# A change to a kernel

A Trainium2 kernel in raw Bass. Each change is traced through the code before it is run; then its result is given, and at the end why.

## The inputs

From the reference program:

~~~python
D_MODEL = 1024
BATCH = 1
SEQ = 256
DEPTH = 4
CHUNK = 64
N_MIXERS = 3
HEAD_DIM = 64
N_HEADS = D_MODEL // HEAD_DIM
D_FF = -(-8 * D_MODEL // (3 * 256)) * 256
RMS_EPS = 1e-6
ROPE_THETA = 10000.0
RW_DECAY_LORA = max(32, int(round(1.8 * D_MODEL ** 0.5 / 32)) * 32)
RW_AAA_LORA = max(32, int(round(1.8 * D_MODEL ** 0.5 / 32)) * 32)
RW_MV_LORA = max(32, int(round(1.3 * D_MODEL ** 0.5 / 32)) * 32)
RW_GATE_LORA = max(32, int(round(0.6 * D_MODEL ** 0.8 / 32)) * 32)
RW_GN_EPS = HEAD_DIM * 1e-5
SB_QBLOCK = 128
DS_TOPK_MAX = 256
DS_IDX_HEADS = 8
DS_IDX_DIM = 64
DS_QBLOCK = CHUNK
DS_IN_WIDTH = 3 * D_MODEL + DS_IDX_HEADS * DS_IDX_DIM + DS_IDX_DIM + DS_IDX_HEADS
N_RWKV = (DEPTH + 2) // 3
N_SB = (DEPTH + 1) // 3
N_DSA = DEPTH // 3
DEPTH_2 = 2
GRID_W = 64
CTX_LEN = 256
EPS = 1e-6
N_MOD = 9
D_FF_2 = 2816
CONV_A_W = 256
CONV_A_K = 3
SGU_W = 256
SGU_GROUPS = 4
SGU_GROUP_W = SGU_W // SGU_GROUPS
CHUNK_2 = 128
DA_HEADS = 4
DA_HEAD_DIM = 64
CONF_W = 256
def setup_inputs(seed=0):
    out = dict(first_inputs(seed))
    for name, value in second_inputs(seed + 1).items():
        if name != "x":
            out[name + "_2"] = value
    return out
def setup_inputs(seed=0):
    import zlib
    import numpy as np
    out = dict(_drawn_inputs(seed))
    spreads = {}
    factors = {'norm_mix': 3.098,
     'norm_ffn': 3.861,
     'rw_w1': 8.0,
     'rw_w2': 8.0,
     'rw_a0': 3.478,
     'rw_v0': 8.0,
     'rw_v1': 3.573,
     'rw_v2': 3.525,
     'rw_k_k': 5.325,
     'rw_k_a': 3.224,
     'rw_ln_w': 7.197,
     'rw_ln_b': 7.513,
     'ds_q_norm': 8.0,
     'ds_k_norm': 8.0,
     'norm_g_2': 4.588,
     'sgu_b_2': 56.1,
     'lam_p_2': 3.077,
     'subln_g_2': 200.0,
     'conf_db_2': 64.0,
     'conf_ln_g_2': 200.0,
     'conf_ln_b_2': 200.0,
     'final_g_2': 23.686}
    for name, (base, spread) in spreads.items():
        noise = np.random.default_rng([zlib.crc32(name.encode()), seed]).standard_normal(out[name].shape)
        drawn = base * np.exp(spread * noise) if base else spread * noise
        out[name] = jnp.asarray(drawn.astype(out[name].dtype))
    for name, factor in factors.items():
        out[name] = (out[name] * factor).astype(out[name].dtype)
    return out
~~~

## The kernel

This version passes the check below. Parts that the changes do not touch are left out, as marked.

~~~python
from contextlib import ExitStack, contextmanager
import numpy as np
import concourse.bass as bass
import concourse.mybir as mybir
F32 = mybir.dt.float32
F32R = mybir.dt.float32r
ACT = mybir.ActivationFunctionType
ALU = mybir.AluOpType
AX_X = mybir.AxisListType.X
P = 128
S = 256
TT = S // P
D = 1024
C = D // P
# ... lines 15 to 21 left out
L_W, L_A, L_G, L_V = 64, 64, 160, 32
# ... lines 23 to 26 left out
DECAY = float(np.exp(np.float64(-0.5)))
# ... lines 28 to 30 left out
RING = 4
KPAN = 8
D2 = 2
N_MOD = 9
# ... lines 35 to 53 left out
    def at(self, eng, sem):
        return self.seen.get((sem, name_of(eng)), 0)
    def start(self, eng, sem, value):
        self.seen[sem, name_of(eng)] = value
    def after(self, eng, sem, n=1):
        have = self.at(eng, sem) + n
        self.start(eng, sem, have)
        if (sem, name_of(eng)) in self.turns:
            i, per = self.turns[sem, name_of(eng)]
            assert have > 0
            return i * per + have
        return have if have > 0 else None
# ... lines 66 to 72 left out
        for sem, k in per.items():
# ... lines 74 to 93 left out
    return Projection(name, C, [(w, 0, 0, 1, 0, operand)], by_chunk=True)
def pair(name, w_a, col_a, kc_a, w_b, col_b, kc_b, n_out, operand_a, operand_b):
    return Projection(name, n_out // P, [(w_a, col_a, 0, kc_a, 0, operand_a), (w_b, col_b, 0, kc_b, 1, operand_b)])
def constants():
# ... lines 98 to 100 left out
    parts = {}
# ... lines 102 to 139 left out
    at, cols, n = {}, [], 0
    for name, a in parts.items():
        a = np.asarray(a, np.float32)
        at[name] = (n, a.shape[1])
# ... lines 144 to 147 left out
    rows, at, n = [], {}, 0
# ... lines 149 to 151 left out
        at[name] = n
# ... lines 153 to 156 left out
    rows, at, n = [], {}, 0
    for name, k in (("conv_a_w_2", CA_K * D2), ("conf_dw_2", CF_K * D2), ("conf_db_2", D2),
                    ("conf_ln_g_2", D2), ("conf_ln_b_2", D2)):
        at[name] = n
# ... lines 161 to 163 left out
def build(nc, a, out, CONST_AT):
    VEC_ROWS, VAT, NV = vector_rows()
    VEC2_ROWS, V2AT, NV2 = vector_rows_256()
    ADA_N = 512
    ADA_ROWS = D // RING
    ADA_GROUPS = N_MOD * D // ADA_N
    ADA_FIRST = ADA_GROUPS - 4 * NCH
    ADA_SETS = 3
    with ExitStack() as ctx:
        place = [-(-nc.sbuf_base // 64) * 64]
        def sb(name, cols, dt=F32, at=None):
            off = place[0] if at is None else at
            t = nc.alloc_sbuf_tensor_at(name, [P, cols], dt, offset=off)
            if at is None:
                place[0] += -(-cols * 4 // 64) * 64
            return t
        def sem(name):
            return ctx.enter_context(nc.semaphore(name))
        def v3(t, n=S):
            return t[:, :].rearrange("p (c t) -> p c t", t=n)
        SLOT = KPAN * P
        AW = S + 64
# ... lines 186 to 192 left out
        a_at = place[0]
        AH, AL = sb("AH", C * AW, F32R), sb("AL", C * S, F32R)
        VEC = sb("VEC", C * AW, at=a_at)
# ... lines 196 to 207 left out
        W = []
# ... lines 209 to 216 left out
        VF = sb("VF", C * S)
        l_at = place[0]
# ... lines 219 to 225 left out
        def const(name):
            o, n = CONST_AT[name]
            return cst[:, o:o + n]
        VEC_v, VEC2_v = v3(VEC, AW)[:, :, AW - NV:AW], v3(VEC2, NV2)
        def vec(name, row, c):
            return VEC_v[:, c, VAT[name] + row:VAT[name] + row + 1]
        def vec_b(name, row):
            return VEC_v[:, :, VAT[name] + row:VAT[name] + row + 1].to_broadcast([P, C, S])
        counts = Counts()
        after, repeat = counts.after, counts.repeat
        const_landed = sem("const_landed")
        rows_landed = sem("rows_landed")
        x_rows_landed = sem("x_rows_landed")
        rows2_landed = sem("rows2_landed")
        const_rest_landed = sem("const_rest_landed")
# ... lines 241 to 246 stand in the diff
        ada_landed = [sem(f"ada_landed{i}") for i in range((ADA_SETS - 1) * RING)]
        hi_ready = sem("hi_ready")
        lo_ready = sem("lo_ready")
        panels_done = sem("panels_done")
        bank_free = sem("bank_free")
# ... lines 252 to 266 left out
        dve_step = sem("dve_step")
        act_step = sem("act_step")
        out_landed = sem("out_landed")
        head_in = sem("head_in")
        head_sums = sem("head_sums")
        head_taken = sem("head_taken")
        root_ready = sem("root_ready")
        lora_in = sem("lora_in")
        lora_mid = sem("lora_mid")
        lora_act = sem("lora_act")
        lora_out = sem("lora_out")
        lora_taken = sem("lora_taken")
# ... lines 279 to 282 left out
        exp_ready = sem("exp_ready")
# ... lines 284 to 364 left out
        for layer in range(DEPTH):
# ... lines 366 to 414 left out
        def steps_of(eng, g, per, step, peel=False, last_straight=False):
            full = g.steps // g.body
            first = 1 if peel or any(counts.at(eng, x) < 0 for x in per) else 0
# ... lines 418 to 429 left out
        def load_panel(sp, g, s, slot, k=0):
# ... lines 431 to 434 left out
            src = w[k0 * P:(k0 + nk) * P, bass.ds(s * g.width + col, g.width)].rearrange("(c p) m -> p c m", p=P)
# ... lines 436 to 444 left out
        def sp_direct(sp, name):
# ... lines 446 to 449 left out
            for rnd in range(ADA_GROUPS):
                if rnd == 1:
                    sp.wait_ge(panels_done, before)
                for j in range(RING):
# ... lines 454 to 459 left out
                    src = w[quarter * ADA_ROWS:(quarter + 1) * ADA_ROWS, group * ADA_N:(group + 1) * ADA_N]
# ... lines 461 to 492 left out
        def act_panels(act, name, work=None, by_hand=False, then=None):
            g = G[name]
            x_next, own = NORM_AFTER.get(name, (None, False))
            split_for = SPLIT_AFTER.get(name)
            at = order.index(g)
            following = order[at + 1] if at + 1 < len(order) else None
            def step(s, j):
                for k in range(g.pps):
                    act.wait_ge(panels_done, after(act, panels_done))
                    if work:
                        work(s, j, k)
                    q = j * g.pps + k + RING
                    if isinstance(s, int) and s * g.pps + k + RING >= g.n_panels:
                        if following and not following.direct:
                            act_round(act, following, s * g.pps + k + RING - g.n_panels)
                    else:
                        act_round(act, g, q)
                    if then:
                        then(s, j, k)
                if split_for:
                    if s > 0:
                        act.wait_ge(bank_free, g.t0 + s)
                    act_high_parts(act, split_for, chunks_until(FFN[split_for].after_own, s))
                if x_next is not None and isinstance(s, int):
                    if own and s > squared[0]:
                        act.wait_ge(bank_free, g.t0 + s)
                    act_squares(act, x_next, s if own else min(C, squared[0] + 2))
            if by_hand:
                return lambda s: step(s, s % g.body)
            n = g.body * g.pps
            per = {panels_done: n, **{r: 16 * n // RING for r in raw_landed}}
            if work:
                per |= work.per
            if then:
                per |= then.per
            steps_of(act, g, per, step, peel=then is not None, last_straight=True)
# ... lines 529 to 594 left out
        def pe_panels(pe, name, fills=1, by_hand=False, chunked=False, chunk_ready=operand_ready, after_first=None):
# ... lines 596 to 603 left out
            def tokens_step(s, j):
                for k, (_, _, k0, nk, _, (oh, ol)) in enumerate(g.panels):
                    slot = (g.p0 + j * g.pps + k) % RING
                    pe.wait_ge(lo_ready, after(pe, lo_ready))
                    for tt in range(TT):
                        if k == 0:
                            free_bank()
                        ps = bank[(g.t0 + j * g.tiles + tt) % RING][:, 0:g.width]
# ... lines 612 to 618 left out
            def step(s, j):
# ... lines 620 to 622 left out
                for k, (_, _, k0, nk, tile, (oh, ol)) in enumerate(g.panels):
                    slot = (g.p0 + j * g.pps + k) % RING
                    ps = bank[(g.t0 + j * g.tiles + tile) % RING]
# ... lines 626 to 645 left out
        def dve_tiles(dve, name, take, per=None, by_hand=False):
            g = G[name]
            def step(s, j):
                dve.wait_ge(panels_done, after(dve, panels_done, g.pps))
                take(s, j, [bank[(g.t0 + j * g.tiles + t) % RING] for t in range(g.tiles)])
            if by_hand:
                return lambda s: step(s, s % g.body)
            steps_of(dve, g, {panels_done: g.body * g.pps, **{k: v * g.body for k, v in (per or {}).items()}}, step)
            dve.wait_ge(bank_free, tiles_of(name))
        def take_copy(dve, dst, scale=None):
            def take(s, j, banks):
                o = dst[:, bass.ds(s * S, S)]
                if scale is None:
                    dve.tensor_copy(o, banks[0][:, 0:S]).then_inc(bank_free, 1)
                else:
                    dve.tensor_scalar(o, banks[0][:, 0:S], scale, None, ALU.mult).then_inc(bank_free, 1)
            return take
# ... lines 663 to 676 left out
        def split(dve, src, dst=None):
            hi, lo = dst or A
            n = src.shape[1] // S
            src = src[:, :].rearrange("p (c t) -> p c t", t=S)
            dve.tensor_copy(hi[:, 0:n], src).then_inc(dve_step, 1)
            dve.wait_ge(dve_step, after(dve, dve_step))
            dve.tensor_tensor(lo[:, 0:n], src, hi[:, 0:n], ALU.subtract).then_inc(operand_ready, 1)
            dve.wait_ge(operand_ready, after(dve, operand_ready))
        def act_norm(act, x, h=None, shift=None):
# ... lines 686 to 688 left out
            act.activation(STD[:, :], bank[4][:, 0:S], ACT.Sqrt, bias=eps[:, 0:1], scale=1.0 / D).then_inc(std_ready, 1)
            if h is None:
                return
            for c in range(C):
                o, i = AH_v[:, c, 0:S], h[:, c * S:(c + 1) * S]
                act.wait_ge(h_ready, after(act, h_ready))
                if shift:
                    act.activation(o, i, ACT.Identity, bias=shift(c)).then_inc(hi_part, 1)
                else:
                    act.activation(o, i, ACT.Copy).then_inc(hi_part, 1)
# ... lines 699 to 730 left out
        def tiles_of(name):
            return G[name].t0 + G[name].n_tiles
# ... lines 733 to 738 left out
        def act_ffn(act, name):
# ... lines 740 to 742 left out
            def gate(s, j, k):
                if k == 0 and isinstance(s, int) and s == 0:
                    act.wait_ge(sums_ready, after(act, sums_ready))
                    act.activation(STD[:, :], bank[4][:, 0:S], ACT.Sqrt, bias=eps[:, 0:1], scale=1.0 / D).then_inc(std_ready, 1)
# ... lines 747 to 763 left out
        def pe_ffn_down(pe, name, by_hand=False):
            return pe_panels(pe, f"{name}.down", chunked=True, chunk_ready=hidden_ready, by_hand=by_hand)
        def dve_ffn(dve, name):
# ... lines 767 to 775 left out
            def step(s, j):
# ... lines 777 to 783 left out
                if f.shift is not None:
                    dve.tensor_reduce(offset[:, 2:3], banks[1][:, S:S + 2], AX_X, ALU.add)
# ... lines 786 to 790 left out
                else:
                    op = dve.scalar_tensor_tensor(hidden, up, offset[:, 2:3], silu[b][:, :], ALU.add, ALU.mult)
# ... lines 793 to 796 left out
                dve.wait_ge(dve_step, after(dve, dve_step))
                dve.tensor_tensor(HL[:, o], hidden, HH[:, o], ALU.subtract).then_inc(hidden_ready, 1)
                dve.wait_ge(hidden_ready, after(dve, hidden_ready))
# ... lines 800 to 807 stand in the diff
                if c % 2 or c == chunks - 1:
                    mm.then_inc(head_sums, 1)
        def dve_heads(dve, take, chunks=C, first=4):
            for c in range(0, chunks, 2):
                dve.wait_ge(head_sums, after(dve, head_sums))
                n = min(2, chunks - c) * S
                op = take(slice(c * S, c * S + n), bank[first + c // 2][:, 0:n])
            return op
        def act_inverse_root(act, t):
            act.activation(t, t, ACT.Ln).then_inc(act_step, 1)
# ... lines 818 to 824 stand in the diff
        Q4 = 512
        N_, GBQ, GCP, GCQ = (CTX[:, k * Q4:(k + 1) * Q4] for k in range(4))
        L_, VT, BT, CT = (W[7][:, k * Q4:(k + 1) * Q4] for k in range(4))
        work = [sb(f"scan{k}", Q4, at=l_at + k * Q4 * 4) for k in range(7)]
        IY, IX, IT, LOFF, RHS, SOL, STATE = (t[:, :] for t in work)
        KK_MIN = 1e-24
        HALF = [slice(h * Q4 // 2, (h + 1) * Q4 // 2) for h in range(2)]
        INV_BANKS = [(bank[0], bank[1], bank[2]), (bank[3], bank[4], bank[6])]
        OUT_BANKS, STATE_BANKS = (bank[5], bank[4]), (bank[2], bank[6])
        ADA_BANK = bank[7]
# ... lines 835 to 841 stand in the diff
        def lora_parts(layer):
            parts = [("w", RW_XB, lw1, L_W), ("a", RW_XB, la1, L_A)]
            if layer:
                parts.append(("v", RW_XA, lv1, L_V))
            return parts + [("g", RW_XB, lg1, L_G)]
        def sp_lora(sp, j):
# ... lines 848 to 853 left out
            sp.dma_start(lgv2[0:32, :], a["rw_g2"][j][P:L_G, :]).then_inc(lora_landed, 16)
            if j:
                sp.dma_start(lv1[:, :].rearrange("p (c m) -> p c m", m=L_V),
# ... lines 857 to 862 stand in the diff
                pe.wait_ge(lora_taken, after(pe, lora_taken, 4))
            base = {"w": 0, "a": 64, "v": 32, "g": 0}[name]
            m = min(n, P)
            w3 = w1[:, :].rearrange("p (c m) -> p c m", m=n)
            for c in range(C):
                mm = pe.matmul(bank[4][base:base + m, 0:S], w3[:, c, 0:m], x[:, c * S:(c + 1) * S],
                               start=c == 0, stop=c == C - 1)
            if n > P:
                for c in range(C):
# ... lines 872 to 878 stand in the diff
                o, cols = bank[4 + t % 4][:, 0:S], slice(t * P, (t + 1) * P)
                if name == "w":
                    mm = pe.matmul(o, lwa2[0:64, cols], lora_wa[0:64, :], start=True, stop=True)
                elif name == "a":
                    mm = pe.matmul(o, lwa2[64:128, cols], lora_wa[64:128, :], start=True, stop=True)
                elif name == "v":
                    mm = pe.matmul(o, lgv2[32:64, cols], lora_gv[32:64, :], start=True, stop=True)
                else:
                    pe.matmul(o, lg2[:, cols], lora_g[:, :], start=True, stop=False)
# ... lines 888 to 893 stand in the diff
                op = act.activation(lora_wa[0:64, :], bank[4][0:64, 0:S], ACT.Tanh)
            elif name == "a":
                op = act.activation(lora_wa[64:128, :], bank[4][64:128, 0:S], ACT.Copy)
            elif name == "v":
                op = act.activation(lora_gv[32:64, :], bank[4][32:64, 0:S], ACT.Copy)
            else:
# ... lines 900 to 905 stand in the diff
                o, i = dst[:, t * S:(t + 1) * S], bank[4 + t % 4][:, 0:S]
                if name == "g":
                    op = act.activation(o, i, ACT.Copy)
                else:
                    b = vec("rw_v0", 0, t) if name == "v" else vec(f"rw_{name}0", j, t)
                    op = act.activation(o, i, ACT.Sigmoid, bias=b)
                op.then_inc(lora_taken, 1)
# ... lines 913 to 918 left out
        def act_entry(act, layer):
            if layer:
# ... lines 921 to 923 left out
                act.activation(STD[:, :], bank[4][:, 0:S], ACT.Sqrt, bias=eps[:, 0:1], scale=1.0 / D).then_inc(std_ready, 1)
            tile = act_panels(act, f"rw{layer}.r", by_hand=True)
            def high(c):
                act.wait_ge(mixed_ready, after(act, mixed_ready))
                act.activation(AH_v[:, c, 0:S], rw_mixed(c), ACT.Copy).then_inc(hi_part, 1)
            for c in range(C):
# ... lines 930 to 932 left out
                act.activation(RW_H[:, c * S:(c + 1) * S], rw_h(c), ACT.Copy).then_inc(h_copied, 1)
# ... lines 934 to 940 left out
        def pe_entry(pe, layer):
# ... lines 942 to 948 left out
            for k in range(C):
# ... lines 950 to 952 left out
                for t in range(C):
                    ps = bank[t // 2][:, (t % 2) * S:(t % 2 + 1) * S]
# ... lines 955 to 959 left out
        def dve_entry(dve, layer):
# ... lines 961 to 970 left out
            for i in range(C + 2):
# ... lines 972 to 976 left out
                if 1 <= i <= C:
# ... lines 978 to 980 left out
                    dve.tensor_tensor(RW_D[:, o + 1:o + S], rw_h(c)[:, 0:S - 1], RW_H[:, o + 1:o + S],
                                      ALU.subtract).then_inc(dve_step, 1)
# ... lines 983 to 985 left out
                    dve.scalar_tensor_tensor(rw_mixed(c), RW_D[:, o:o + S], vec("rw_mix", 2 * layer, c), rw_h(c),
                                             ALU.mult, ALU.add).then_inc(mixed_ready, 1)
                if i >= 2:
                    c = i - 2
                    dve.wait_ge(hi_part, after(dve, hi_part))
                    dve.tensor_tensor(AL_v[:, c, :], rw_mixed(c), AH_v[:, c, 0:S], ALU.subtract).then_inc(operand_ready, 1)
            dve.wait_ge(mixed_ready, after(dve, mixed_ready, 2))
            dve.wait_ge(operand_ready, after(dve, operand_ready, 2))
        def dve_take_r(dve, layer):
            dve.wait_ge(panels_done, after(dve, panels_done, C))
            for b in range(RING):
                dve.tensor_copy(RW_R[:, b * 2 * S:(b + 1) * 2 * S], bank[b][:, :]).then_inc(bank_free, 2)
            dve.wait_ge(bank_free, tiles_of(f"rw{layer}.r"))
        def act_rwkv(act, layer):
            j = layer // 3
            parts = lora_parts(layer)
            act_entry(act, layer)
            if layer == 0:
                act_cond(act)
# ... lines 1005 to 1020 stand in the diff
                    act.activation(t, bank[5 + k % 2][:, :], ACT.Copy).then_inc(turned_taken, 1)
                act.wait_ge(rhs_ready, after(act, rhs_ready))
                act.activation(RHS, bank[3][:, :], ACT.Copy).then_inc(rhs_taken, 1)
                for lv in range(1, 6):
                    for h, banks in zip(HALF, INV_BANKS):
                        act.wait_ge(inv_half, after(act, inv_half))
                        act.activation(IT[:, h], banks[0][:, h], ACT.Copy).then_inc(inv_half_taken, 1)
                act_ada_rows(act, ADA_BANK, 4)
                for h, banks in zip(HALF, INV_BANKS):
                    act.wait_ge(sol_ready, after(act, sol_ready))
                    act.activation(SOL[:, h], banks[0][:, h], ACT.Copy, scale=-1.0).then_inc(sol_taken, 1)
                act_ada_place(act, layer // 3, ADA_BANK, ADA_FIRST + 4 * ch, 4)
            out_panels = G[f"rw{layer}.out"]
            for slot in range(RING):
                counts.start(act, raw_landed[slot], 16 * out_panels.p0 // RING)
                act_round(act, out_panels, slot)
            act.wait_ge(head_taken, after(act, head_taken))
            act_inverse_root(act, RW_Y[:, :])
            act_panels(act, f"rw{layer}.out")
        def pe_ada_half(pe, rnd, half, ps):
            for j in range(RING):
                group, quarter = ada_panel_of(rnd, j)
                row = group if group < ADA_FIRST else (group - ADA_FIRST) % RING
# ... lines 1044 to 1057 left out
        def act_ada_rows(act, ps, groups):
            act.wait_ge(direct_used, after(act, direct_used, RING * groups))
            act.activation(ada_tok[0:32 * groups, :], ps[0:32 * groups, :], ACT.Copy).then_inc(ada_rows, 1)
# ... lines 1061 to 1067 left out
        def pe_ada_start(pe, layer):
            for slot in range(RING):
                counts.start(pe, raw_landed[slot], 16 * G[f"ada{layer // 3}"].p0 // RING)
            pe.wait_ge(bank_free, tiles_of(f"rw{layer}.v"))
# ... lines 1072 to 1075 left out
        def pe_scan(pe, layer):
            V = rw_values(layer)
# ... lines 1078 to 1158 left out
        def pe_rwkv(pe, layer):
            parts = lora_parts(layer)
            pe_entry(pe, layer)
            if layer == 0:
                pe_small_tables(pe)
            pe.wait_ge(lora_landed, after(pe, lora_landed, 16 * (9 if layer else 7)))
# ... lines 1165 to 1179 stand in the diff
            pe_panels(pe, f"rw{layer}.out")
        def dve_scan(dve, layer):
            def masked(dst, src, mask):
                return dve.tensor_tensor(dst.rearrange("p (c t) -> p c t", t=DH), src.rearrange("p (c t) -> p c t", t=DH),
                                         const(mask).unsqueeze(1).to_broadcast([P, dst.shape[1] // DH, DH]), ALU.mult)
            def eye_minus(t):
                v = t.rearrange("p (c t) -> p c t", t=DH)
                return dve.scalar_tensor_tensor(v, v, -1.0, const("eye64").unsqueeze(1).to_broadcast([P, C, DH]),
                                                ALU.mult, ALU.add)
            wend = WEND[:, :].rearrange("p (c n) -> p c n", n=NCH)
            for ch in range(NCH):
# ... lines 1191 to 1212 left out
                for k, h in enumerate(HALF):
                    dve.wait_ge(chunk_out, after(dve, chunk_out))
                    cs = slice(k * C // 2, (k + 1) * C // 2)
# ... lines 1216 to 1219 left out
                    src = STATE_BANKS[k][:, h]
                    if ch:
                        dve.tensor_tensor(STATE[:, h], STATE[:, h], src, ALU.add).then_inc(dve_step, 1)
                        dve.wait_ge(dve_step, after(dve, dve_step))
                        src = STATE[:, h]
                    dve.tensor_tensor(STATE[:, h].rearrange("p (c t) -> p c t", t=DH), src.rearrange("p (c t) -> p c t", t=DH),
                                      wend[:, cs, ch:ch + 1].to_broadcast([P, C // 2, DH]), ALU.mult).then_inc(state_ready, 1)
                    dve.wait_ge(state_ready, after(dve, state_ready))
            y.then_inc(head_in, 1)
            dve.wait_ge(head_in, after(dve, head_in))
        def dve_rwkv(dve, layer):
            j = layer // 3
            V = rw_values(layer)
            dve_entry(dve, layer)
            def mixed(k, dst):
                for c in range(C):
                    cs = slice(c * S, (c + 1) * S)
# ... lines 1237 to 1239 left out
            mixed(3, RW_XB).then_inc(lora_in, 1)
            dve.wait_ge(lora_in, after(dve, lora_in))
            mixed(1, RW_XA).then_inc(dve_step, 1)
# ... lines 1243 to 1246 left out
            split(dve, RW_XA)
            dve.wait_ge(lora_mid, after(dve, lora_mid))
            mixed(4, RW_XB).then_inc(lora_in, 1)
            dve.wait_ge(lora_in, after(dve, lora_in))
            op = mixed(2, RW_XA)
            if layer:
                op.then_inc(lora_in, 1)
                dve.wait_ge(lora_in, after(dve, lora_in))
            else:
                op.then_inc(dve_step, 1)
                dve.wait_ge(dve_step, after(dve, dve_step))
# ... lines 1258 to 1305 stand in the diff
            dve.tensor_copy(WEND[:, :].unsqueeze(2), g64[1][:, :, CHUNK - 1:CHUNK])
            dve.tensor_tensor(RW_Q[:, :], RW_R[:, :], RW_CUM[:, :], ALU.mult)
            dve.wait_ge(exp_ready, after(dve, exp_ready))
            dve.tensor_tensor(RW_C[:, :], RW_K[:, :], RW_XB[:, :], ALU.mult)
            dve.tensor_tensor(b[:, :], b[:, :], RW_XB[:, :], ALU.mult).then_inc(scan_in, 1)
            dve.wait_ge(scan_in, after(dve, scan_in))
            dve_scan(dve, layer)
            y, yc = RW_Y, RW_P
            dve_heads(dve, lambda s, ps: dve.scalar_tensor_tensor(
                yc[:, s], ps, -1.0 / DH, y[:, s], ALU.mult, ALU.add)).then_inc(dve_step, 1)
            dve.wait_ge(dve_step, after(dve, dve_step))
            dve.tensor_tensor(b[:, :], yc[:, :], yc[:, :], ALU.mult).then_inc(head_in, 1)
            dve.wait_ge(head_in, after(dve, head_in))
            dve_heads(dve, lambda s, ps: dve.tensor_scalar(y[:, s], ps, 1.0 / DH, GN_EPS, ALU.mult, ALU.add)).then_inc(head_taken, 1)
            dve.wait_ge(head_taken, after(dve, head_taken))
# ... lines 1321 to 1323 left out
            dve.wait_ge(lora_taken, after(dve, lora_taken, 8))
            for c in range(C):
                cs = slice(c * S, (c + 1) * S)
                op = dve.scalar_tensor_tensor(yc[:, cs], yc[:, cs], vec("rw_ln_w", j, c), RW_BONUS[:, cs], ALU.mult, ALU.add)
            op.then_inc(dve_step, 1)
            dve.wait_ge(dve_step, after(dve, dve_step))
            for c in range(C):
                cs = slice(c * S, (c + 1) * S)
# ... lines 1332 to 1341 left out
        SB_N = SB_AT[TT]
# ... lines 1343 to 1347 left out
        SB_BANK = (4, 5, 2, 3)
        def head_rows(hd):
            return slice(DH * (hd % 2), DH * (hd % 2) + DH), hd // 2
        def pe_sb(pe):
# ... lines 1352 to 1354 left out
            pe.wait_ge(bank_free, tiles_of("sb.v"))
# ... lines 1356 to 1404 left out
        def act_sb(act):
# ... lines 1406 to 1409 left out
            def softplus(pair_):
# ... lines 1411 to 1413 left out
                for hd in pair_:
                    act.wait_ge(act_step, after(act, act_step))
                    act.activation(SB_SP[hd % 4], SB_SP[hd % 4], ACT.Exp, scale=-1.0).then_inc(act_step, 1)
                for hd in pair_:
                    act.wait_ge(act_step, after(act, act_step))
                    act.activation(SB_SP[hd % 4], SB_SP[hd % 4], ACT.Ln, bias=1.0).then_inc(exps_ready, 1)
            softplus(pairs[0])
            for g, pair_ in enumerate(pairs):
                if g + 1 < len(pairs):
                    softplus(pairs[g + 1])
                for hd in pair_:
                    act.wait_ge(logit_ready, after(act, logit_ready))
                    act.activation(SB_LOG[hd % 8], SB_LOG[hd % 8], ACT.Exp).then_inc(att_raw, 1)
# ... lines 1427 to 1429 left out
        def dve_sb(dve, layer):
# ... lines 1431 to 1434 left out
            def masked(hd):
                b = hd % 4
                dve.wait_ge(exps_ready, after(dve, exps_ready))
                ps = bank[SB_BANK[b]][:, 0:SB_N]
# ... lines 1439 to 1769 left out
        def sp_setup(sp):
            sp.dma_start(cst[:, 0:IDENT], a["const"][:, 0:IDENT]).then_inc(const_landed, 16)
# ... lines 1772 to 1784 left out
        def sp_const_rest(sp):
            sp.dma_start(cst[:, IDENT:], a["const"][:, IDENT:]).then_inc(const_rest_landed, 16)
        N_TABLES = len(VEC2_ROWS) + 7
        def pe_turn_in(pe, src, quarters=((0, 0), (1, 1), (2, 2), (3, 3))):
# ... lines 1789 to 1806 left out
        def pe_small_tables(pe):
# ... lines 1808 to 1810 left out
            pe.transpose(bank[5][:, 2 * NV2:2 * NV2 + 12], ROWS3[0:12, :], const("ident")[0:12, 0:12]).then_inc(vec_turned, 1)
# ... lines 1812 to 1818 left out
        def dve_setup(dve):
# ... lines 1820 to 1833 left out
            dve.tensor_copy(VEC_v, bank[6][:, 0:C * NV].rearrange("p (c n) -> p c n", n=NV)).then_inc(vec_ready, 1)
# ... lines 1835 to 1840 left out
        def act_setup(act):
# ... lines 1842 to 1848 left out
            act.activation(X_SUMS, X_SUMS, ACT.Sqrt, bias=eps[:, 0:1], scale=1.0 / D).then_inc(std_ready, 1)
        def pe_turn_out(pe, src):
            pe.wait_ge(turn_in, after(pe, turn_in))
            for k in range(4):
                tt, half = k // 2, k % 2
                for q in range(4):
                    c = half * 4 + q
                    mm = pe.transpose(bank[k][:, q * P:(q + 1) * P], src[:, c * S + tt * P:c * S + (tt + 1) * P], const("ident"))
# ... lines 1857 to 1865 left out
                sp.dma_start(out[0, tt * P:(tt + 1) * P, :], OUTROWS[:, tt * D:(tt + 1) * D]).then_inc(out_landed, 16)
            sp.wait_ge(out_landed, after(sp, out_landed, 16 * TT))
        STREAM = {"x": X, "c": CTX}
# ... lines 1869 to 1875 stand in the diff
            for n, name in enumerate(("c_2", "c_ctx_2")):
                op = act.activation(cond[:, :].rearrange("p (c n) -> p c n", n=32)[:, :, n:n + 1],
                                    VEC_v[:, :, VAT[name]:VAT[name] + 1], ACT.Silu)
            op.then_inc(cond_ready, 1)
        def act_lambda(act):
            act.wait_ge(lam_sums, after(act, lam_sums))
            act.activation(LAM[:, 0:2], bank[6][:, 0:2], ACT.Exp).then_inc(lam_exp, 1)
        def pe_lambda(pe):
            pe.wait_ge(lam_in, after(pe, lam_in))
            pe.matmul(bank[6][:, 0:2], const("headones"), LAM[:, 2:4], start=True, stop=True).then_inc(lam_sums, 1)
        def dve_lambda_in(dve, l):
            v = VEC3[:, 2 + 4 * l:6 + 4 * l].rearrange("p (a b) -> p a b", b=2)
            dve.tensor_tensor(LAM[:, 2:4], v[:, :, 0], v[:, :, 1], ALU.mult).then_inc(lam_in, 1)
            dve.wait_ge(lam_in, after(dve, lam_in))
        def dve_lambda_out(dve, l):
            dve.wait_ge(lam_exp, after(dve, lam_exp))
            dve.tensor_tensor(LAM[:, 4:5], LAM[:, 1:2], LAM[:, 0:1], ALU.subtract).then_inc(dve_step, 1)
            dve.wait_ge(dve_step, after(dve, dve_step))
            dve.tensor_scalar(LAM[:, 5:6], LAM[:, 4:5], -lam_init[l], None, ALU.add).then_inc(dve_step, 1)
            dve.wait_ge(dve_step, after(dve, dve_step))
        def dve_modulation(dve, l):
            dve.wait_ge(ada_ready, (1 + NCH) * (l + 1))
            b4 = both[l][:, :].rearrange("p (n c s) -> p n c s", c=C, s=2)
            row = VAT["b_ada_2"] + l * N_MOD
            bias = VEC_v[:, :, row:row + N_MOD].rearrange("p c n -> p n c")
            for k, s in enumerate("xc"):
                m = MOD[l, s]
                dve.tensor_tensor(m.rearrange("p (n c) -> p n c", c=C), b4[:, :, :, k], bias, ALU.add).then_inc(dve_step, 1)
                dve.wait_ge(dve_step, after(dve, dve_step))
                for n in range(3):
                    g = VAT["norm_g_2"] + 3 * l + n
                    dve.scalar_tensor_tensor(
                        GAIN[l, s][:, n * C:(n + 1) * C], m[:, (3 * n + 1) * C:(3 * n + 2) * C], 1.0,
                        VEC_v[:, :, g], ALU.add, ALU.mult).then_inc(dve_step, 1)
# ... lines 1910 to 1922 left out
        for layer in range(DEPTH):
# ... lines 1924 to 1992 left out
        def pe_total(pe, src, chunks=2):
# ... lines 1994 to 2022 left out
        def pe_diff(pe, s):
            parts = keys_of(s)
# ... lines 2025 to 2052 left out
        def act_diff(act, s):
            nk = S * len(keys_of(s))
            def powers(u):
                b = u % 2
                act.wait_ge(da_max, after(act, da_max))
                for m in range(2):
                    op = act.activation(DP[b][m][:, 0:nk], bank[4 + m][:, 0:nk], ACT.Exp, scale=DA_D ** -0.5,
                                        bias=da_top[:, 4 * b + m:4 * b + m + 1],
# ... lines 2061 to 2533 left out
    table, at = constants()
# ... lines 2535 to 2542 left out
~~~

## The check

Each version is built for the chip and then run in the instruction-level simulator with its race detector on. The run must end, and the outputs must be finite and agree with the reference within bounds. A version can fail by a data race, a semaphore race, a deadlock, NaN or inf, wrong values, a read of memory that it has not written, or a refusal by the build. The simulator fills memory that was never written with NaN and refuses most reads of bytes that still belong to an earlier tile.

## Change 1, to the kernel above

~~~diff
--- before.py
+++ after.py
@@ -241,6 +241,9 @@
         diag_ready = sem("diag_ready")
         rstd_ready = sem("rstd_ready")
         h_copied = sem("h_copied")
+        keys_ready = sem("keys_ready")
+        blend_ready = sem("blend_ready")
+        bonus_ready = sem("bonus_ready")
         mixed_ready = sem("mixed_ready")
         lora_landed = sem("lora_landed")
         raw_landed = [sem(f"raw_landed{i}") for i in range(RING)]
@@ -800,8 +803,8 @@
             counts.start(dve, bank_free, g.t0)
             steps_of(dve, g, {panels_done: 4, gate_ready: 0, silu_ready: 2, bank_free: 4, dve_step: 4, hidden_ready: 2}, step)
             dve.wait_ge(bank_free, tiles_of(f"{name}.up"))
-        def pe_heads(pe, mat, src, chunks=C, first=4):
-            pe.wait_ge(head_in, after(pe, head_in))
+        def pe_heads(pe, mat, src, chunks=C, first=4, ready=head_in):
+            pe.wait_ge(ready, after(pe, ready))
             for c in range(chunks):
                 mm = pe.matmul(bank[first + c // 2][:, (c % 2) * S:(c % 2 + 1) * S], mat, src[:, c * S:(c + 1) * S],
                                start=True, stop=True)
@@ -818,7 +821,9 @@
             act.wait_ge(act_step, after(act, act_step))
             act.activation(t, t, ACT.Exp, scale=-0.5).then_inc(root_ready, 1)
         offset = sb("offset", 4)
+        LAM = sb("LAM", 8)
         RW_H, RW_D, RW_XA, RW_XB, RW_R, RW_K, RW_A, RW_CUM, RW_G = W[0], W[1], W[2], CTX, W[3], W[4], W[6], W[7], W[8]
+        RW_T, KEPT = W[8], LAM
         RW_Q, RW_P, RW_B, RW_C, RW_Y, RW_BONUS = W[3], W[0], W[1], W[4], W[6], W[2]
         lora_wa, lora_g, lora_gv = silu[0], silu[1], hid
         WEND = sb("WEND", C * NCH)
@@ -835,7 +840,7 @@
         VISITS = 1 + 5 * 4 + 4
         ADA_VISITS = (0, 3, 6, 9, 12, 15, 18, 20)
         cond = sb("cond", C * 32)
-        ada_tok = sb("ada_tok", ADA_N, at=l_at + 7 * Q4 * 4)
+        ada_tok = sb("ada_tok", ADA_N, at=a_at + C * AW * 4)
         both = [sb(f"both{l}", N_MOD * C * 2) for l in range(D2)]
         def rw_values(layer):
             return VF if layer == 0 else W[5]
@@ -857,6 +862,9 @@
                                             a["rw_v1"][j - 1].rearrange("(c p) m -> p c m", p=P)).then_inc(lora_landed, 16)
                 sp.dma_start(lgv2[32:64, :], a["rw_v2"][j - 1]).then_inc(lora_landed, 16)
         def pe_lora(pe, part, first=False):
+            pe_lora_in(pe, part, first)
+            pe_lora_out(pe, part)
+        def pe_lora_in(pe, part, first=False):
             name, x, w1, n = part
             pe.wait_ge(lora_in, after(pe, lora_in))
             if not first:
@@ -872,7 +880,10 @@
                     mm = pe.matmul(bank[5][0:n - P, 0:S], w3[:, c, P:n], x[:, c * S:(c + 1) * S],
                                    start=c == 0, stop=c == C - 1)
             mm.then_inc(lora_mid, 1)
-            pe.wait_ge(lora_act, after(pe, lora_act))
+        def pe_lora_out(pe, part, act_known=False):
+            name = part[0]
+            if not act_known:
+                pe.wait_ge(lora_act, after(pe, lora_act))
             for t in range(C):
                 if t >= 4:
                     pe.wait_ge(lora_taken, after(pe, lora_taken))
@@ -888,6 +899,9 @@
                     mm = pe.matmul(o, lgv2[0:32, cols], lora_gv[0:32, :], start=False, stop=True)
                 mm.then_inc(lora_out, 1)
         def act_lora(act, part, j):
+            act_lora_mid(act, part)
+            act_lora_out(act, part, j)
+        def act_lora_mid(act, part):
             name = part[0]
             act.wait_ge(lora_mid, after(act, lora_mid))
             if name == "w":
@@ -900,6 +914,8 @@
                 act.activation(lora_g[:, :], bank[4][:, 0:S], ACT.Sigmoid)
                 op = act.activation(lora_gv[0:32, :], bank[5][0:32, 0:S], ACT.Sigmoid)
             op.then_inc(lora_act, 1)
+        def act_lora_out(act, part, j):
+            name = part[0]
             dst = {"w": RW_CUM, "a": RW_A, "v": RW_XA, "g": RW_G}[name]
             for t in range(C):
                 act.wait_ge(lora_out, after(act, lora_out))
@@ -1005,16 +1021,38 @@
             act_lora(act, parts[0], j)
             act_panels(act, f"rw{layer}.k")
             act_lora(act, parts[1], j)
-            act_panels(act, f"rw{layer}.v")
-            for part in parts[2:]:
-                act_lora(act, part, j)
+            if layer:
+                act_lora(act, parts[2], j)
+            act.wait_ge(bank_free, tiles_of(f"rw{layer}.k"))
+            act.wait_ge(lora_in, after(act, lora_in, len(parts)))
+            for c in range(C):
+                cs, scale = slice(c * S, (c + 1) * S), vec("rw_k_k", j, c)
+                act.activation(RW_P[:, cs], RW_K[:, cs], ACT.Copy, scale=scale)
+                op = act.activation(RW_B[:, cs], RW_K[:, cs], ACT.Square, scale=scale)
+            op.then_inc(keys_ready, 1)
+            tile = act_panels(act, f"rw{layer}.v", by_hand=True)
+            tile(0)
+            act_lora_mid(act, parts[-1])
+            tile(1)
+            act.wait_ge(lora_taken, after(act, lora_taken, 8 * len(parts)) - 8)
+            for c in range(C):
+                cs = slice(c * S, (c + 1) * S)
+                op = act.activation(RW_T[:, cs], RW_A[:, cs], ACT.Identity, scale=vec("rw_k_a", j, c), bias=KEPT[:, c:c + 1])
+            op.then_inc(blend_ready, 1)
+            tile(2)
+            tile(3)
             act.wait_ge(head_taken, after(act, head_taken))
-            act_inverse_root(act, RW_BONUS[:, :])
+            act_inverse_root(act, RW_T[:, :])
             act.wait_ge(decay_ready, after(act, decay_ready))
-            act.activation(RW_CUM[:, :], RW_XB[:, :], ACT.Exp, scale=-DECAY).then_inc(exp_ready, 1)
-            act.activation(RW_XB[:, :], RW_XB[:, :], ACT.Exp, scale=DECAY).then_inc(exp_ready, 1)
+            act.activation(RW_XB[:, :], RW_CUM[:, :], ACT.Exp, scale=DECAY).then_inc(exp_ready, 1)
+            act.wait_ge(exp_ready, after(act, exp_ready))
+            act.activation(RW_CUM[:, :], RW_CUM[:, :], ACT.Exp, scale=-DECAY).then_inc(exp_ready, 1)
+            act.wait_ge(exp_ready, after(act, exp_ready))
+            for s in range(4, C):
+                tile(s)
             act_ada_rows(act, bank[0], ADA_FIRST)
             act_ada_place(act, layer // 3, bank[0], 0, ADA_FIRST)
+            act_lora_out(act, parts[-1], j)
             for ch in range(NCH):
                 for k, t in enumerate((VT, BT, CT)):
                     act.wait_ge(turned_ready, after(act, turned_ready))
@@ -1165,15 +1203,23 @@
             pe_lora(pe, parts[0], first=True)
             pe_panels(pe, f"rw{layer}.k")
             pe_lora(pe, parts[1])
-            pe_panels(pe, f"rw{layer}.v")
-            for part in parts[2:]:
-                pe_lora(pe, part)
-            pe.wait_ge(lora_taken, after(pe, lora_taken, 4))
+            tile = pe_panels(pe, f"rw{layer}.v", by_hand=True)
+            if layer:
+                pe_lora(pe, parts[2])
+            tile(0)
+            pe_lora_in(pe, parts[-1])
+            tile(1)
             if layer == 0:
                 pe.wait_ge(const_rest_landed, after(pe, const_rest_landed, 16))
-            pe_heads(pe, const("headones"), RW_D)
-            pe_heads(pe, const("headones"), RW_D)
+            pe.wait_ge(lora_act, after(pe, lora_act))
+            pe_heads(pe, const("headones"), RW_B, ready=keys_ready)
+            for s in range(2, C):
+                tile(s)
+            pe_heads(pe, const("headones"), RW_T)
             pe_ada_start(pe, layer)
+            pe.wait_ge(bonus_ready, after(pe, bonus_ready))
+            pe_lora_out(pe, parts[-1], act_known=True)
+            pe.wait_ge(lora_taken, after(pe, lora_taken, 4))
             pe_scan(pe, layer)
             pe_heads(pe, const("headones"), RW_Y)
             pe_heads(pe, const("headones"), RW_D)
@@ -1258,48 +1304,56 @@
             dve_tiles(dve, f"rw{layer}.k", take_copy(dve, RW_K))
             split(dve, RW_XA)
             dve.wait_ge(lora_mid, after(dve, lora_mid))
+            row = VAT["rw_k_a"] + j
+            dve.tensor_scalar(KEPT[:, :].unsqueeze(2), VEC_v[:, :, row:row + 1], -1.0, 1.0, ALU.mult, ALU.add)
             mixed(5, RW_XB).then_inc(lora_in, 1)
             dve.wait_ge(lora_in, after(dve, lora_in))
-            dve_tiles(dve, f"rw{layer}.v", take_copy(dve, V))
+            kk, b, t = RW_P, RW_B, RW_T
+            tile = dve_tiles(dve, f"rw{layer}.v", take_copy(dve, V), by_hand=True)
+            tile(0)
             dve.wait_ge(lora_taken, after(dve, lora_taken, 16))
-            if layer:
-                dve.wait_ge(lora_mid, after(dve, lora_mid))
-                dve.wait_ge(lora_taken, after(dve, lora_taken, 8))
-                dve.tensor_tensor(RW_D[:, :], VF[:, :], V[:, :], ALU.subtract).then_inc(dve_step, 1)
-                dve.wait_ge(dve_step, after(dve, dve_step))
-                dve.tensor_tensor(RW_D[:, :], RW_D[:, :], RW_XA[:, :], ALU.mult).then_inc(dve_step, 1)
-                dve.wait_ge(dve_step, after(dve, dve_step))
-                dve.tensor_tensor(V[:, :], V[:, :], RW_D[:, :], ALU.add)
-            kk, b = RW_P, RW_B
-            dve.tensor_tensor(v3(kk), v3(RW_K), vec_b("rw_k_k", j), ALU.mult).then_inc(dve_step, 1)
-            dve.wait_ge(dve_step, after(dve, dve_step))
-            dve.tensor_tensor(b[:, :], kk[:, :], kk[:, :], ALU.mult).then_inc(head_in, 1)
-            dve.wait_ge(head_in, after(dve, head_in))
-            t = RW_BONUS
-            dve.scalar_tensor_tensor(v3(t), v3(RW_A), -1.0, vec_b("rw_k_a", j), ALU.add, ALU.mult).then_inc(dve_step, 1)
-            dve.wait_ge(dve_step, after(dve, dve_step))
-            dve.scalar_tensor_tensor(RW_K[:, :], t[:, :], 1.0, RW_K[:, :], ALU.add, ALU.mult).then_inc(dve_step, 1)
-            dve.wait_ge(dve_step, after(dve, dve_step))
-            dve_heads(dve, lambda s, ps: dve.tensor_scalar(t[:, s], ps, KK_MIN, None, ALU.max)).then_inc(head_taken, 1)
-            dve.wait_ge(head_taken, after(dve, head_taken))
-            dve.wait_ge(lora_mid, after(dve, lora_mid))
             if layer == 0:
                 dve.wait_ge(const_rest_landed, after(dve, const_rest_landed, 16))
             for c in range(C):
                 cs = slice(c * S, (c + 1) * S)
-                op = dve.tensor_tensor_scan(RW_XB[:, cs], const("carry"), RW_CUM[:, cs], 0.0, ALU.mult, ALU.add)
+                op = dve.tensor_tensor_scan(RW_CUM[:, cs], const("carry"), RW_CUM[:, cs], 0.0, ALU.mult, ALU.add)
             op.then_inc(decay_ready, 1)
             dve.wait_ge(decay_ready, after(dve, decay_ready))
-            dve.tensor_tensor(b[:, :], RW_R[:, :], RW_K[:, :], ALU.mult).then_inc(dve_step, 1)
-            dve.wait_ge(dve_step, after(dve, dve_step))
-            dve.tensor_tensor(v3(b), v3(b), vec_b("rw_r_k", j), ALU.mult).then_inc(head_in, 1)
-            dve.wait_ge(head_in, after(dve, head_in))
+            tile(1)
+            dve.wait_ge(blend_ready, after(dve, blend_ready))
+            dve.tensor_tensor(RW_K[:, :], t[:, :], RW_K[:, :], ALU.mult).then_inc(dve_step, 1)
+            dve.wait_ge(dve_step, after(dve, dve_step))
+            dve_heads(dve, lambda s, ps: dve.tensor_scalar(t[:, s], ps, KK_MIN, None, ALU.max)).then_inc(head_taken, 1)
+            dve.wait_ge(head_taken, after(dve, head_taken))
+            tile(2)
+            tile(3)
             dve.wait_ge(root_ready, after(dve, root_ready))
             dve.tensor_tensor(kk[:, :], kk[:, :], t[:, :], ALU.mult).then_inc(dve_step, 1)
             dve.wait_ge(dve_step, after(dve, dve_step))
-            dve_heads(dve, lambda s, ps: dve.tensor_tensor(t[:, s], ps, V[:, s], ALU.mult))
+            tile(4)
+            for c in range(C):
+                cs = slice(c * S, (c + 1) * S)
+                op = dve.scalar_tensor_tensor(t[:, cs], RW_R[:, cs], vec("rw_r_k", j, c), RW_K[:, cs], ALU.mult, ALU.mult)
+            op.then_inc(head_in, 1)
+            dve.wait_ge(head_in, after(dve, head_in))
+            tile(5)
             dve.tensor_tensor(b[:, :], kk[:, :], RW_A[:, :], ALU.mult).then_inc(dve_step, 1)
             dve.wait_ge(dve_step, after(dve, dve_step))
+            tile(6)
+            tile(7)
+            dve.wait_ge(bank_free, tiles_of(f"rw{layer}.v"))
+            if layer:
+                dve.wait_ge(head_sums, counts.at(dve, head_sums) + C // 2)
+                dve.wait_ge(lora_taken, after(dve, lora_taken, 8))
+                dve.tensor_tensor(t[:, :], VF[:, :], V[:, :], ALU.subtract).then_inc(dve_step, 1)
+                dve.wait_ge(dve_step, after(dve, dve_step))
+                dve.tensor_tensor(t[:, :], t[:, :], RW_XA[:, :], ALU.mult).then_inc(dve_step, 1)
+                dve.wait_ge(dve_step, after(dve, dve_step))
+                dve.tensor_tensor(V[:, :], V[:, :], t[:, :], ALU.add).then_inc(dve_step, 1)
+                dve.wait_ge(dve_step, after(dve, dve_step))
+            dve_heads(dve, lambda s, ps: dve.tensor_tensor(RW_BONUS[:, s], ps, V[:, s], ALU.mult)).then_inc(bonus_ready, 1)
+            dve.wait_ge(lora_mid, after(dve, lora_mid, len(lora_parts(layer)) - 2))
+            dve.wait_ge(exp_ready, after(dve, exp_ready))
             dve.wait_ge(exp_ready, after(dve, exp_ready))
             g64 = [x[:, :].rearrange("p (g t) -> p g t", t=CHUNK) for x in (kk, RW_CUM)]
             dve.tensor_tensor(g64[0][:, :, 1:CHUNK], g64[0][:, :, 1:CHUNK], g64[1][:, :, 0:CHUNK - 1], ALU.mult)
@@ -1869,7 +1923,6 @@
         mods, gains = sb("mods", 4 * N_MOD * C), sb("gains", 4 * 3 * C)
         MOD = {(l, s): mods[:, (2 * l + k) * N_MOD * C:(2 * l + k + 1) * N_MOD * C] for l in range(D2) for k, s in enumerate("xc")}
         GAIN = {(l, s): gains[:, (2 * l + k) * 3 * C:(2 * l + k + 1) * 3 * C] for l in range(D2) for k, s in enumerate("xc")}
-        LAM = sb("LAM", 8)
         lam_init = [0.8 - 0.6 * float(np.exp(-0.3 * l)) for l in range(D2)]
         def act_cond(act):
             act.wait_ge(vec_ready, after(act, vec_ready))
~~~

### Trace

**Step 1. The diff by hunk.**
- 241: three semaphores, `keys_ready`, `blend_ready`, `bonus_ready`.
- 800: `pe_heads` takes `ready=head_in`.
- 818: `LAM` allocated earlier; `RW_T` = W[8] (also RW_G), `KEPT` = LAM.
- 835: `ada_tok` moves from `l_at + 7*Q4*4` to `a_at + C*AW*4`.
- 857, 872, 888, 900: `pe_lora` and `act_lora` split into in/out and mid/out halves, banks 4 to 7.
- 1005: ACT does keys, blend, both decay exponentials, and v tiles by hand; the g output moves after the ada rows.
- 1165: PE interleaves v tiles with heads and lora.
- 1258: DVE is reordered, the scan runs in place in RW_CUM, and waits on `lora_mid` and `exp_ready` change.
- 1869: the old LAM allocation goes.

**Step 2. Is KEPT legal and ordered?** `KEPT[:, :].unsqueeze(2)` is [128, 8, 1], and `VEC_v[:, :, row:row + 1]` is [128, 8, 1] with C = 8. The value is 1 - k_a. DVE writes it before `mixed(5, RW_XB).then_inc(lora_in, 1)`, and ACT waits for `after(act, lora_in, len(parts))`. In layer 0 the increments are mixed(3), mixed(4), mixed(5): 3, against len(parts) = 3. In layer 3 mixed(2) adds one: 4 against 4, reaching 7 in total. The keys are therefore read and written after the last mix on DVE, which frees W[0] and W[1]. `RW_K` is complete by `bank_free >= tiles_of(k)`.

**Step 3. Does ada_tok at the new place hit live data?** AW = 320, so the offset is a_at + 8·320·4 = a_at + 10240, a multiple of 64 and hence the start of AL. VEC lies in AH and ends at 10240. The 2048 bytes cover AL's first columns. ACT writes them in `act_ada_rows` after `direct_used`, which PE raises in `pe_ada_start`, behind `bank_free >= tiles_of(v)`; all v matmuls reading AL are over. The old place sits directly behind the seven scan tiles in the l_at region; what else lies there is in lines left out.

**Step 4. Do heads and lora collide in banks 4 to 7?** PE runs `pe_lora_in` for g (banks 4, 5) after `lora_taken` +4 of the prior part, then waits for `lora_act`, which ACT raises after reading both banks. Heads on RW_B then fill banks 4 to 7. Heads on RW_T wait for `head_in`, which DVE raises after its own `head_taken` wait, so the first sums have been read. The g outputs wait for `bonus_ready`, raised by the last DVE read. All three reuses are ordered.

**Step 5. Can the v tiles starve?** One bank per tile, RING = 4. PE tile(4) needs DVE tile(0), done early. Tile(5) needs DVE tile(1), after the decay scan. Tile(6) needs DVE tile(2), behind `blend_ready` and the key heads; PE issued those heads before tile(2), and the blend comes after ACT tile(1). Tile(7) needs DVE tile(3), the next DVE line. ACT then waits for `head_taken`, which DVE gives before its tile(2), and DVE waits for `root_ready`, which follows ACT tile(3). No cycle appears here. Whether `pe_panels(..., by_hand=True)` waits for the split when it is created stands in left-out lines; it matters to layer 3, where ACT's v output overwrites RW_XA.

**Step 6. The blend's own count.** `after(act, lora_taken, 8 * len(parts)) - 8` gives 24 - 8 = 16 in layer 0 (w and a), and 24 + 32 - 8 = 48 in layer 3 (w, a, v on top of 24), provided ACT counts this semaphore nowhere else. Both are ACT's own earlier increments.

**Step 7. lora_mid on DVE.** Two waits come earlier, for w and a. The new `len(lora_parts(layer)) - 2` adds 1 in layer 0 (3 in total) and 2 in layer 3 (4 there). PE raises one per part: 3 and 4. These counts balance.

**Step 8. exp_ready: does every wait have an increment?** The old ACT block has two increments: RW_CUM from RW_XB, then RW_XB. The new block also has two:
`act.activation(RW_XB[:, :], RW_CUM[:, :], ACT.Exp, scale=DECAY).then_inc(exp_ready, 1)` and `act.activation(RW_CUM[:, :], RW_CUM[:, :], ACT.Exp, scale=-DECAY).then_inc(exp_ready, 1)`.
ACT waits for its own 1 and 2, which are met.

On DVE the old code waited once before `g64` (the context line closing the hunk) and once more after `dve.tensor_tensor(RW_Q...)`, before `RW_C`. That makes two waits for two increments. The new hunk adds another `dve.wait_ge(exp_ready, after(dve, exp_ready))` above the context line. The hunk ends at old line 1305, the first g64 product; the lines from `dve.tensor_copy(WEND...)` on are unchanged, and the next hunk starts at 1869. So the wait before `RW_C` remains.

In layer 0, `after` adds 1 per call from 0: the DVE waits are for 1, 2, and, before `RW_C`, 3. ACT has raised 2.

**Step 9. Can anything supply the third increment?** After the exponentials ACT runs tile(4) to tile(7), the ada rows and the g output, then the scan, whose first line waits for `turned_ready`. None of the printed lines there increments `exp_ready`. In order for PE to run the scan's products, DVE must pass `scan_in`, which is attached to the instruction after the `RW_C` product, behind the wait for 3. PE finishes its g output, then stands in `pe_scan`; ACT stands at `turned_ready`; DVE stands at `exp_ready >= 3`. The next `exp_ready` increments on ACT are in layer 3, behind this scan. A left-out surplus increment before this point is the only escape, and two waits against two increments in the passing code give no sign of one.

**Step 10. Remaining places.** RW_XB is overwritten by ACT only after it saw g's `lora_mid`, so PE's reads are over. The in-place exponential of RW_CUM follows the one that reads it, with a wait between. The copy with a per-partition `scale` rests on the Trainium skill's ScalarE page, which gives scale as an immediate or a [128,1] pointer; the builder's own handling of Copy is not shown.

**Step 11. Weighing.** The extra wait on `exp_ready` is met in layer 0 on every schedule and asks for 3 where 2 can arrive. DVE, PE and ACT then stand still. The unseen points of steps 5 and 10 are only possible faults. The forecast is a hang in the first RWKV layer, before the scan.

Verdict before the run: it deadlocks (chance of passing: 4 in 100).

### Result

The version deadlocked.

~~~text
DeadlockException: Deadlock detected!
simulate(): machine quiescent with 20 timeline(s) still parked — deadlock:
  core 0 I-11386: parked on SemWait { wait: SyncWait { sync_type: semaphore, id: 162, ant_name: Some("scan_in"), wait_mode: sem_ge_imm, wait_value: Some(1), wait_reg: None }, receive_overhead_ns: 12 }
  core 0 I-329: parked on SemWait { wait: SyncWait { sync_type: semaphore, id: 159, ant_name: Some("direct_used"), wait_mode: sem_ge_imm, wait_value: Some(9), wait_reg: None }, receive_overhead_ns: 0 }
  core 0 I-33398: parked on SemWait { wait: SyncWait { sync_type: semaphore, id: 160, ant_name: Some("exp_ready"), wait_mode: sem_ge_imm, wait_value: Some(3), wait_reg: None }, receive_overhead_ns: 7 }
  core 0 I-4033: parked on SemWait { wait: SyncWait { sync_type: semaphore, id: 125, ant_name: Some("hi_ready"), wait_mode: sem_ge_reg, wait_value: None, wait_reg: Some("Pool_tmp_4030") }, receive_overhead_ns: 35 }
  core 0 I-6044: parked on SemWait { wait: SyncWait { sync_type: semaphore, id: 164, ant_name: Some("turned_ready"), wait_mode: sem_ge_imm, wait_value: Some(1), wait_reg: None }, receive_overhead_ns: 8 }
[cut]
~~~

## Trying a fix

Steps 8 and 9 found it: `exp_ready` is parked at `wait_value: Some(3)`, leaving `scan_in` and `turned_ready` parked at 1. Both counted waits belong before `g64`, which reads the second exponential, `RW_CUM`; the surplus wait is therefore the old one before `RW_C`.

~~~diff
--- before.py
+++ after.py
@@ -1360,5 +1360,4 @@
             dve.tensor_copy(WEND[:, :].unsqueeze(2), g64[1][:, :, CHUNK - 1:CHUNK])
             dve.tensor_tensor(RW_Q[:, :], RW_R[:, :], RW_CUM[:, :], ALU.mult)
-            dve.wait_ge(exp_ready, after(dve, exp_ready))
             dve.tensor_tensor(RW_C[:, :], RW_K[:, :], RW_XB[:, :], ALU.mult)
             dve.tensor_tensor(b[:, :], b[:, :], RW_XB[:, :], ALU.mult).then_inc(scan_in, 1)
~~~

DVE now takes two `exp_ready` counts per RWKV layer against ACT's two, and both precede every read of `RW_CUM` and `RW_XB`, so `scan_in` can be raised. The scan and layer 3 now run for the first time: the moved `ada_tok`, the shared `LAM` and the `RW_XA` split against ACT's v output could hide a race. The printed orderings speak against one, so a pass is more likely than not. Chance of passing: 77 in 100.

The patched version passed the check.

The run confirms that the deleted wait was the surplus one, and that the moved `ada_tok` and the shared `LAM` hid no fault that the check finds; the patched version was not run on a chip. The patch cures the fault and gives up no part of the change. The forecast's "every read of `RW_CUM` and `RW_XB`" is too wide: `tensor_tensor_scan` reads `RW_CUM` earlier. True is every DVE read of the exponentials.

## Why change 1 failed

A wait for n needs increments that add up to n and can arrive before it; the rule comes from the code's own counting. Before the change, two waits on DVE met two increments, one ahead of `g64` and one ahead of `RW_C`. The Trainium skill's page on hangs lists an unsatisfiable set of semaphore waits as a cause, so a chip would hang too (not run).

The trace in hindsight. Step 8 decided the case, and step 9's chain holds as well, though `pe_scan` itself is left out.

Step 7's two earlier `lora_mid` waits are both printed, one before `mixed(4, RW_XB)` and one before `mixed(5, RW_XB)`; its balance agrees with the run.

The patched version, which differs only by the deleted wait, settles for the simulator the doubt of step 5 about `by_hand=True` and of step 10 about a per-partition `scale` on a copy. It carries no second fault that the check found.

To carry over. When a change moves or adds a wait on a counted semaphore, list every wait on that semaphore that the engine still makes, including those in unchanged lines just past the hunk, and compare the count that each asks for with the increments that can arrive before it.
